# A change to a kernel

A Trainium2 kernel in Tile. Each change is traced through the code before it is run; then its result is given, and at the end why.

## The reference

~~~python
import jax
import jax.numpy as jnp
from jax import lax
import numpy as np
D_MODEL = 1024
BATCH = 1
SEQ = 1024
DEPTH = 1
DEC_BATCH = 1
DEC_SEQ = 64
PAST_LEN = 512
CHUNK = 64
LEFT_CHUNKS = 8
BAND = 512
N_HEADS_SB = 8
N_HEADS_CB = 8
HEAD_DIM = 64
WIDTH_SB = 512
WIDTH_CB = 512
REL_CLIP = 128
Q_BLOCK = 128
EPS = 1e-6
NEG_INF = -1e30
ATTN_SCALE = 0.125
IN_COLS = 6144
SPLIT_POINTS = (512, 1024, 1536, 2048, 2560, 3072, 3584, 4096, 5120)
kernel_name = "hybrid_stickbreak_chunkband_stream_step"
def rms_norm(x, w):
    xf = x.astype(jnp.float32)
    ms = jnp.mean(xf * xf, axis=-1, keepdims=True)
    return (xf * lax.rsqrt(ms + EPS)).astype(x.dtype) * w
def project(x, norm_w, w_in, q_norm_w, k_norm_w):
    h = rms_norm(x, norm_w) @ w_in
    sb_q, sb_k, sb_v, sb_z, cb_q, cb_k, cb_v, cb_z, g_sb, g_cb = jnp.split(h, SPLIT_POINTS, axis=-1)
    lead = x.shape[:-1]
    sb_q = sb_q.reshape(lead + (N_HEADS_SB, HEAD_DIM))
    sb_k = sb_k.reshape(lead + (N_HEADS_SB, HEAD_DIM))
    sb_v = sb_v.reshape(lead + (N_HEADS_SB, HEAD_DIM))
    cb_q = rms_norm(cb_q.reshape(lead + (N_HEADS_CB, HEAD_DIM)), q_norm_w)
    cb_k = rms_norm(cb_k.reshape(lead + (N_HEADS_CB, HEAD_DIM)), k_norm_w)
    cb_v = cb_v.reshape(lead + (N_HEADS_CB, HEAD_DIM))
    return sb_q, sb_k, sb_v, sb_z, cb_q, cb_k, cb_v, cb_z, g_sb, g_cb
def stick_breaking(q, k, v, q_pos, k_pos):
    z = jnp.einsum("bqhd,bkhd->bhqk", q, k).astype(jnp.float32) * ATTN_SCALE
    causal = k_pos[None, :] < q_pos[:, None]
    log_beta = jax.nn.log_sigmoid(z)
    log_keep = jnp.where(causal, jax.nn.log_sigmoid(-z), 0.0)
    suffix = lax.cumsum(log_keep, axis=3, reverse=True) - log_keep
    w = jnp.where(causal, jnp.exp(log_beta + suffix), 0.0)
    return jnp.einsum("bhqk,bkhd->bqhd", w.astype(v.dtype), v)
def band_attention(q, k, v, q_pos, k_pos, rel_bias):
    s = jnp.einsum("...qhd,...khd->...hqk", q, k).astype(jnp.float32) * ATTN_SCALE
    rel = jnp.clip(q_pos[..., :, None] - k_pos[..., None, :], -REL_CLIP, REL_CLIP) + REL_CLIP
    bias = jnp.moveaxis(rel_bias[:, rel], 0, -3).astype(jnp.float32)
    mask = (k_pos >= 0)[..., None, None, :]
    s = jnp.where(mask, s + bias, NEG_INF)
    p = jax.nn.softmax(s, axis=-1).astype(v.dtype)
    return jnp.einsum("...hqk,...khd->...qhd", p, v)
def chunk_band(kv, nc):
    b = kv.shape[0]
    kc = kv.reshape((b, nc, CHUNK) + kv.shape[2:])
    kp = jnp.pad(kc, ((0, 0), (LEFT_CHUNKS, 0), (0, 0), (0, 0), (0, 0)))
    return jnp.concatenate([kp[:, o:o + nc] for o in range(LEFT_CHUNKS + 1)], axis=2)
def merge(x, o_sb, z_sb, o_cb, z_cb, g_sb, g_cb, w_proj_sb, w_proj_cb, w_out):
    lead = x.shape[:-1]
    b_sb = (o_sb.reshape(lead + (WIDTH_SB,)) * jax.nn.silu(z_sb)) @ w_proj_sb
    b_cb = (o_cb.reshape(lead + (WIDTH_CB,)) * jax.nn.silu(z_cb)) @ w_proj_cb
    h = jax.nn.sigmoid(g_sb) * b_sb + jax.nn.sigmoid(g_cb) * b_cb
    return x + h @ w_out
def setup_inputs(seed: int = 0) -> dict:
    key = jax.random.key(seed)
    ks = jax.random.split(key, 14)
    f = jnp.float32
    r = min(BAND, PAST_LEN)
    def nrm(k, shape, scale):
        return jax.random.normal(k, shape, f) * scale
    return {
        "x_prompt": nrm(ks[0], (BATCH, SEQ, D_MODEL), 1.0),
        "x_sample": nrm(ks[1], (DEC_BATCH, DEC_SEQ, D_MODEL), 1.0),
        "cache_sb_k": nrm(ks[2], (DEPTH, DEC_BATCH, PAST_LEN, N_HEADS_SB, HEAD_DIM), 1.0),
        "cache_sb_v": nrm(ks[3], (DEPTH, DEC_BATCH, PAST_LEN, N_HEADS_SB, HEAD_DIM), 1.0),
        "cache_cb_k": nrm(ks[4], (DEPTH, DEC_BATCH, r, N_HEADS_CB, HEAD_DIM), 1.0),
        "cache_cb_v": nrm(ks[5], (DEPTH, DEC_BATCH, r, N_HEADS_CB, HEAD_DIM), 1.0),
        "norm_w": 1.0 + nrm(ks[6], (DEPTH, D_MODEL), 0.05),
        "w_in": nrm(ks[7], (DEPTH, D_MODEL, IN_COLS), D_MODEL ** -0.5),
        "q_norm_w": 1.0 + nrm(ks[8], (DEPTH, HEAD_DIM), 0.05),
        "k_norm_w": 1.0 + nrm(ks[9], (DEPTH, HEAD_DIM), 0.05),
        "rel_bias": nrm(ks[10], (DEPTH, N_HEADS_CB, 2 * REL_CLIP + 1), 0.5),
        "w_proj_sb": nrm(ks[11], (DEPTH, WIDTH_SB, D_MODEL), WIDTH_SB ** -0.5),
        "w_proj_cb": nrm(ks[12], (DEPTH, WIDTH_CB, D_MODEL), WIDTH_CB ** -0.5),
        "w_out": nrm(ks[13], (DEPTH, D_MODEL, D_MODEL), D_MODEL ** -0.5),
    }
def reference(x_prompt, x_sample, cache_sb_k, cache_sb_v, cache_cb_k, cache_cb_v,
              norm_w, w_in, q_norm_w, k_norm_w, rel_bias, w_proj_sb, w_proj_cb, w_out):
    b, t, _ = x_prompt.shape
    tn = x_sample.shape[1]
    p = cache_sb_k.shape[2]
    r = cache_cb_k.shape[2]
    nc = t // CHUNK
    nb = t // Q_BLOCK
    keep = min(BAND, t)
    pos_p = jnp.arange(t)
    qpos_blocks = pos_p.reshape(nb, Q_BLOCK)
    cb_qpos = pos_p.reshape(nc, CHUNK)
    cb_kpos = (jnp.arange(nc)[:, None] - LEFT_CHUNKS) * CHUNK + jnp.arange((LEFT_CHUNKS + 1) * CHUNK)[None, :]
    sb_s_kpos = jnp.arange(p + tn)
    s_qpos = p + jnp.arange(tn)
    cb_s_kpos = p - r + jnp.arange(r + tn)
    y_p, y_s = x_prompt, x_sample
    sb_k_p, sb_v_p, cb_k_p, cb_v_p = [], [], [], []
    sb_k_s, sb_v_s, cb_k_s, cb_v_s = [], [], [], []
    for l in range(DEPTH):
        sq, sk, sv, sz, cq, ck, cv, cz, gs, gc = project(y_p, norm_w[l], w_in[l], q_norm_w[l], k_norm_w[l])
        qb = jnp.moveaxis(sq.reshape(b, nb, Q_BLOCK, N_HEADS_SB, HEAD_DIM), 1, 0)
        o_sb = lax.map(lambda a: stick_breaking(a[0], sk, sv, a[1], pos_p), (qb, qpos_blocks))
        o_sb = jnp.moveaxis(o_sb, 0, 1).reshape(b, t, N_HEADS_SB, HEAD_DIM)
        o_cb = band_attention(cq.reshape(b, nc, CHUNK, N_HEADS_CB, HEAD_DIM),
                              chunk_band(ck, nc), chunk_band(cv, nc),
                              cb_qpos, cb_kpos, rel_bias[l])
        o_cb = o_cb.reshape(b, t, N_HEADS_CB, HEAD_DIM)
        y_p_next = merge(y_p, o_sb, sz, o_cb, cz, gs, gc, w_proj_sb[l], w_proj_cb[l], w_out[l])
        sb_k_p.append(sk)
        sb_v_p.append(sv)
        cb_k_p.append(ck[:, t - keep:])
        cb_v_p.append(cv[:, t - keep:])
        sq2, sk2, sv2, sz2, cq2, ck2, cv2, cz2, gs2, gc2 = project(y_s, norm_w[l], w_in[l], q_norm_w[l], k_norm_w[l])
        k_all = jnp.concatenate([cache_sb_k[l].astype(sk2.dtype), sk2], axis=1)
        v_all = jnp.concatenate([cache_sb_v[l].astype(sv2.dtype), sv2], axis=1)
        o_sb2 = stick_breaking(sq2, k_all, v_all, s_qpos, sb_s_kpos)
        kb = jnp.concatenate([cache_cb_k[l].astype(ck2.dtype), ck2], axis=1)
        vb = jnp.concatenate([cache_cb_v[l].astype(cv2.dtype), cv2], axis=1)
        o_cb2 = band_attention(cq2, kb, vb, s_qpos, cb_s_kpos, rel_bias[l])
        y_s_next = merge(y_s, o_sb2, sz2, o_cb2, cz2, gs2, gc2, w_proj_sb[l], w_proj_cb[l], w_out[l])
        sb_k_s.append(sk2)
        sb_v_s.append(sv2)
        cb_k_s.append(ck2)
        cb_v_s.append(cv2)
        y_p, y_s = y_p_next, y_s_next
    return (y_p, y_s,
            jnp.stack(sb_k_p), jnp.stack(sb_v_p), jnp.stack(cb_k_p), jnp.stack(cb_v_p),
            jnp.stack(sb_k_s), jnp.stack(sb_v_s), jnp.stack(cb_k_s), jnp.stack(cb_v_s))
_drawn_inputs = setup_inputs
def setup_inputs(seed=0):
    import zlib
    import numpy as np
    out = dict(_drawn_inputs(seed))
    spreads = {}
    factors = {'cache_sb_k': 4.589, 'cache_cb_k': 3.275, 'q_norm_w': 8.0, 'rel_bias': 4.11}
    for name, (base, spread) in spreads.items():
        noise = np.random.default_rng([zlib.crc32(name.encode()), seed]).standard_normal(out[name].shape)
        drawn = base * np.exp(spread * noise) if base else spread * noise
        out[name] = jnp.asarray(drawn.astype(out[name].dtype))
    for name, factor in factors.items():
        out[name] = (out[name] * factor).astype(out[name].dtype)
    return out
~~~

## The kernel

This version passes the check below. Parts that the changes do not touch are left out, as marked.

~~~python
from contextlib import ExitStack
import concourse.bass as bass
import concourse.tile as tile
from concourse import mybir
from concourse._compat import with_exitstack
from concourse.masks import make_identity
F32 = mybir.dt.float32
F32R = mybir.dt.float32r
AF = mybir.ActivationFunctionType
OP = mybir.AluOpType
AX = mybir.AxisListType
PS = bass.MemoryType.PSUM
# ... lines 13 to 17 left out
T = NP + NS
# ... lines 19 to 24 left out
HF = T // 2
XC = [(0, 256), (256, HF)]
XO = HF
SW = 576
@with_exitstack
def hybrid_step_kernel(ctx: ExitStack, tc: tile.TileContext, x_prompt, x_sample, c_sbk, c_sbv, c_cbk, c_cbv,
# ... lines 31 to 71 left out
    d_t1 = [dram.tile([128, HF], F32, name=f"d_t1{k}") for k in range(4)]
# ... lines 73 to 140 left out
    def make_t(tm, pool):
        x = lambda s, h, k, c: xhl[s][h][:, k, c * HF:(c + 1) * HF].bitcast(F32)
        t = lambda n, s, k: tm[n][s][:, k, :HF]
# ... lines 144 to 148 left out
        def total(n, k, first, *rest):
            d = pool.tile([128, HF], F32, name="d")
# ... lines 151 to 167 left out
    def fetch(e, pool, name):
        assert e == len(late_d)
        late_d.append(pool.tile([128, HF], F32, name=name, bufs=2))
        SP.dma_start(late_d[e], d_t1[late_x(e)[1]])
    def late_add(e):
        x = lambda s, h, c: xhl[s][h][:, late_x(e)[1], c * XO:c * XO + HF].bitcast(F32)
# ... lines 174 to 180 left out
    def late_put(tm, e):
        n, k = late_x(e)
        hi, lo = (tm[n][s][:, k, :HF] for s in range(2))
        A.activation(hi, late_d[e], AF.Copy)
        lows.append((V, lo, late_d[e], hi))
    psF = ctx.enter_context(tc.tile_pool(name="af", bufs=2, space=PS))
    with ExitStack() as ph:
        sx = ExitStack()
        natx = sx.enter_context(tc.tile_pool(name="natx", bufs=2))
        pn = ph.enter_context(tc.tile_pool(name="pn", bufs=2))
# ... lines 191 to 195 left out
        pad(pn, 64)
        pad(p1, 288)
        pad(p0, 96)
        xs = pn.tile([128, KT, 128], F32R, name="xs", bufs=1)
# ... lines 200 to 224 left out
        half = pn.tile([128, 8], F32, name="half", bufs=1)
        G.memset(half, -0.5)
        wqk = pn.tile([128, 2, 64], F32, name="wqk", bufs=1)
# ... lines 228 to 430 left out
        quad, comb, made, u = {}, {}, {}, {}
# ... lines 432 to 513 left out
        s1t = [pn.tile([128, 4, 256], F32, name=f"made{j}", bufs=1) for j in (3, 2)]
        at, opened = 0, {}
# ... lines 516 to 540 left out
        for i in range(2, nb):
# ... lines 542 to 545 left out
            for ti, t in enumerate(TO):
# ... lines 547 to 558 left out
                if (i, ti) == (3, 2):
                    cache_load("sb")
                if ti in (3, 6):
                    h = ti // 6
                    if i + 1 < nb:
                        W.split((i + 1, h))
                        if i + 2 < nb:
                            load_nat(i + 2, h)
                        elif h == 0:
                            load_quad(0, 1, 1, wpool, "wraw", 2)
                        else:
                            load_quad(0, 0, 1, wpool, "wraw", 2)
                            load_quad(0, 0, 0, natx, "wrawx", 1)
                if (i, ti) in rb_at:
                    make_rb(rb_at.index((i, ti)))
                put_lows()
                if (i, ti) == (nb - 1, 2):
                    for n in (1, 2):
                        made[n] = pn.tile([128, 4, 256], F32, name=f"made{n}", bufs=1)
                    sum_w(made[1], quad[0, 0, 1], quad[0, 1, 1], OP.add)
                    load_quad(0, 1, 0, wpool, "wraw", 2)
                if (i, ti) == (nb - 1, 4):
                    sum_w(made[2], made[1], quad[0, 0, 0], OP.subtract)
                    split_quad(0, made[2])
                if (i, ti) == (nb - 1, 5):
                    sum_w(quad[0, 0, 0], quad[0, 0, 0], quad[0, 0, 1], OP.subtract)
                    split_quad(1, made[1])
                if (i, ti) == (nb - 1, 7):
                    sum_w(quad[0, 1, 0], quad[0, 1, 0], made[2], OP.subtract)
                    load_quad(1, 1, 1, pn, "made1", 1)
                    u[0, "3"] = pn.tile([128, 4, 256], F32, name="made2", bufs=1)
                if (i, ti) == (nb - 1, 8):
                    split_quad(3, quad[0, 0, 1], G)
                    put_lows()
                if (i, ti) in jobs_at:
                    next(tjobs)
                if (i, ti) == (4, 4):
                    cache_load("cb")
                for b, at in (("sb", [(3, 5), (3, 7), (4, 0), (4, 2)]), ("cb", [(4, 8), (5, 1), (5, 3), (5, 5)])):
                    if (i, ti) in at:
                        cache_pair(b, at.index((i, ti)))
                if (i, ti) in ((2, 1), (2, 5)):
                    for s in range(2):
                        h = ti // 4
                        for c in range(2):
                            o = (512, XO + 512)[c]
                            G.tensor_copy(xhl[s][h][:, :, o:o + 32],
                                          xs[:, 4 * h:4 * h + 4, 64 * s + 32 * c:64 * s + 32 * c + 32])
                if (i, ti) == (2, 0):
                    V.tensor_scalar(wqk[:, 0], wqk[:, 0], -0.125, None, op0=OP.mult)
        psB = nu = nd = rw = ws = None
        def bank_of(b, c):
            return (psQ if b == "2" else psB).tile([128, 512], F32, name=f"b{b}{c}")
        def put_v(j, w, half, c, v):
            a, n = half * 512 + c * 256, slice(256 * w, 256 * w + 256)
            both = lambda d, a: d[a:a + 256, n].rearrange("(t q) n -> q t n", q=128)
            v = v.rearrange("p (t n) -> p t n", t=2)
            SP.dma_start(both(VD[j][0], a), v)
            if j == 0:
                SP.dma_start(both(o_sbv_p, a), v)
            elif half:
                SP.dma_start(both(o_cbv_p, a - 512), v)
        def sample(j, h, ws_):
            if h == 0:
                made["a", j] = psF.tile([128, 512], F32, name="acc")[:, :256]
            ps = made["a", j]
            for k in range(4):
                for n in range(2):
                    TE.matmul(ps, xs[:, 4 * h + k], ws_[n][:, k], start=h == k == n == 0, stop=h == n == 1 and k == 3)
            if h:
                put_s(j, 1, fold(nu.tile([128, 512], F32, name="o")[0:64], ps))
        half_of = lambda h, c: (lambda s, k, tt: xhl[s][h][:, k, c * XO + tt * 128:c * XO + tt * 128 + 128])
        sum_of = lambda n: (lambda s, k, tt: tms[n][s][:, k, tt * 128:tt * 128 + 128])
        LEFT = {1: sum_of(1), 2: sum_of(0), 6: half_of(1, 1), 4: sum_of(2), 5: sum_of(3)}
        ORDER = [(0, 1), (0, 2), (0, 6), (0, 0), (1, 2), (1, 1), (1, 6), (0, 4), (1, 0), (1, 4), (1, 5), (0, 5)]
        BANKS = {0: "2", 1: "3", 2: "1", 4: "3", 5: "2", 6: "1", 7: "3", 9: "2"}
        u[0, "2"], banks = s1t[0], {}
        def evac_p(j, s, c, ps):
            two = lambda v: v[:, 2 * c:2 * c + 2].rearrange("p t n -> p (t n)")
            if s < 3:
# ... lines 639 to 645 stand in the diff
            nonlocal psB, nu, nd, rw, ws
            put_lows()
            if at[0] == 0:
                post_nat(*pend.pop(0))
            if at == (0, 1):
                norm_nat(*raw1)
                pend.append(raw1[:3])
                for e in range(2):
                    fetch(e, tq, "d")
            elif at == (0, 2):
                load_quad(1, 0, 1, wpool, "wraw", 2)
                split_quad(2, quad[0, 1, 0])
            elif at == (0, 3):
                sample(0, 0, comb[3])
                late_add(0)
            elif at == (1, 0):
                assert not pend
                p1x.close()
                open_t((2,))
                pst.close()
                psB = sx.enter_context(tc.tile_pool(name="a2p", bufs=1, space=PS))
                late_put(tms, 0)
            elif at == (1, 1):
                fetch(2, tq, "d")
                p1hx.close()
                rw = rwx.enter_context(tc.tile_pool(name="rw", bufs=1, side="right"))
                nu = ph.enter_context(tc.tile_pool(name="nu", bufs=2))
                nd = ndx.enter_context(tc.tile_pool(name="nd", bufs=2))
                load_quad(1, 0, 0, rw, "r00", 1)
                load_quad(1, 1, 0, rw, "r10", 1)
                for n in "23":
                    u[1, n] = nd.tile([128, 4, 256], F32, name="u" + n, bufs=1)
                SP.dma_start(u[1, "2"][:].rearrange("p t n -> p (t n)"), d_s1)
            elif at == (1, 2):
                late_add(1)
                late_put(tms, 1)
            elif at == (1, 3):
                for n in (1, 2):
                    made[n] = rw.tile([128, 4, 256], F32, name=f"r{n}", bufs=1)
                sum_w(made[1], quad[1, 0, 1], quad[1, 1, 1], OP.add)
                split_quad(4, made[1])
                fetch(3, tq, "d")
                late_add(2)
                late_put(tms, 2)
            elif at == (2, 1):
                sum_w(made[2], made[1], quad[1, 0, 0], OP.subtract)
                split_quad(5, made[2])
                late_add(3)
                late_put(tms, 3)
                for e in (4, 5):
                    fetch(e, nd, "dl")
            elif at == (4, 0):
                sum_w(quad[1, 1, 0], quad[1, 1, 0], made[2], OP.subtract)
                split_quad(6, quad[1, 1, 0])
                late_add(4)
            elif at == (4, 2):
                for e in (6, 7):
                    fetch(e, tq, "d")
                late_add(5)
            elif at == (5, 1):
                split_quad(7, quad[0, 0, 0])
            elif at == (5, 3):
                made[3] = natx.tile([128, 4, 256], F32, name="wrawx", bufs=1)
                sum_w(made[3], quad[1, 0, 0], quad[1, 0, 1], OP.subtract)
            elif at == (6, 0):
                rwx.close()
                open_t((3,))
                late_put(tms, 4)
                split_quad(8, quad[1, 0, 1])
            elif at == (6, 1):
                late_put(tms, 5)
            elif at == (6, 2):
                split_quad(9, made[3])
                late_add(6)
                late_put(tms, 6)
            elif at == (7, 0):
                split_quad(10, quad[1, 1, 1])
                load_quad(0, 1, 1, wpool, "wraw", 2)
                late_add(7)
                late_put(tms, 7)
            elif at == (7, 3):
                load_raw(0)
            elif at == (9, 1):
                split_quad(11, quad[0, 1, 1])
# ... lines 730 to 735 stand in the diff
                ndx.close()
                ws = sx.enter_context(tc.tile_pool(name="ws", bufs=3, side="right"))
                presum(1)
                prep(1, V)
        rwx, ndx = ExitStack(), ExitStack()
        for q, (j, s) in enumerate(ORDER):
            if s == 0:
                if j:
                    sample(j, 0, comb[q])
                continue
            wh, wl = comb[q]
            for c in range(2):
                for tt in range(2):
                    part((q, 2 * c + tt))
                    if tt == 0 and s != 5:
                        banks[j, s, c] = bank_of(BANKS[q], c)
                    ps = banks[j, 4 if s == 5 else s, c]
                    o = ps[:, 256 * tt:256 * tt + 256]
                    for k in range(4):
                        for e, (xe, w) in enumerate(((0, wh), (1, wh), (0, wl))):
                            TE.matmul(o, LEFT[s](xe, k, 2 * c + tt), w[:, k], start=s != 5 and k == e == tt == 0,
                                      stop=k == 3 and e == 2, skip_group_check=True)
                evac_p(j, s, c, ps)
            if s == 5:
                sample(j, 1, comb[q])
        assert not list(tjobs)
    with ExitStack() as ph:
        up = ph.enter_context(tc.tile_pool(name="a2u", bufs=3))
        LEAD, HB = 5, 4
        later = []
        def soon(n, f):
            later.append([n, f])
        def step():
            for e in later[:]:
                e[0] -= 1
                if e[0] < 0:
                    later.remove(e)
                    e[1]()
        def stores(pair, half, c, src, dst):
            a, b = XC[c]
            for o, n0, n in pieces(half * HF + a, half * HF + b):
                pair(dst[..., n0:n0 + n], src[..., o:o + n])
        def emit(i, w, half, c, src, ps):
            kind, _, arg = pairs[i]
            n = XC[c][1] - XC[c][0]
            plain = lambda d, s: SP.dma_start(d, s)
            if kind in ("sig", "silu", "copy"):
                sg = up.tile([128, 2, 288], F32R, name="hl", bufs=HB)[:, 0].bitcast(F32)
                A.activation(sg[:, :n], src[:, :n], AF.Copy if kind == "copy" else AF.Sigmoid)
                if kind == "silu":
                    V.tensor_tensor(out=sg[:, :n], in0=sg[:, :n], in1=src[:, :n], op=OP.mult)
                soon(0, lambda: stores(plain, half, c, sg[:, :n], arg[w][:]))
                return
            h = up.tile([128, 2, 288], F32R, name="hl", bufs=HB)
            A.activation(h[:, 0, :n], src[:, :n], AF.Copy)
            V.tensor_tensor(out=h[:, 1, :n], in0=src[:, :n], in1=h[:, 0, :n].bitcast(F32), op=OP.subtract)
            p = arg + w
            dst = (d_kT if kind == "k" else d_qT)["sb"][p]
            soon(0, lambda: stores(rdma, half, c, h[:, :, :n], dst[:]))
            if kind == "q":
                return
            kf = src
            if ps:
                kf = up.tile([128, 288], F32, name="kf", bufs=2)
                V.tensor_copy(kf[:, :n], src[:, :n])
            def out():
                pt = psF.tile([128, 512], F32, name="acc")
                ko = up.tile([128, 256], F32, name="ko", bufs=4)
                cols = slice(p * 128, (p + 1) * 128)
                a = half * 512 + c * 256
                for t in range(2):
                    TE.transpose(pt[:, t * 128:(t + 1) * 128], kf[:, t * 128:(t + 1) * 128], ident)
                if c:
                    TE.transpose(pt[:32, 256:384], kf[:, 256:288], ident)
                    kos = up.tile([32, 128], F32, name="kos", bufs=4)
                    A.activation(kos, pt[:32, 256:384], AF.Copy)
                    SP.dma_start(o_sbk_s[32 * half:32 * half + 32, cols], kos)
                A.activation(ko, pt[:, :256], AF.Copy)
                SP.dma_start(o_sbk_p[a:a + 256, cols].rearrange("(t q) c -> q t c", q=128),
                             ko[:].rearrange("p (t c) -> p t c", c=128))
# ... lines 816 to 849 left out
        right = [lambda s: xhl[s][0][:, :, 0:HF], lambda s: tms[1][s], lambda s: tms[0][s],
                 lambda s: xhl[s][1][:, :, 0:HF], lambda s: tms[2][s], lambda s: tms[3][s],
                 lambda s: xhl[s][1][:, :, HF:T]]
# ... lines 853 to 905 left out
    psT = att.enter_context(tc.tile_pool(name="at", bufs=2, space=PS))
# ... lines 907 to 1462 left out
    def load_ow(n, pool, name, bufs=None):
# ... lines 1464 to 1489 left out
        elif s in (4, 6):
# ... lines 1491 to 1710 left out
~~~

## The check

Each version is built for the chip and then run in the instruction-level simulator with its race detector on. The run must end, and the outputs must be finite and agree with the reference within bounds. A version can fail by a data race, a semaphore race, a deadlock, NaN or inf, wrong values, a read of memory that it has not written, or a refusal by the build. The simulator fills memory that was never written with NaN and refuses most reads of bytes that still belong to an earlier tile. Tile gives a tile its slot at its first write; tiles of one tag take their slots in the order in which the code first writes them, while other ready work may be reordered; a deadlock over slots is found when the kernel is built.

## Change 1, to the kernel above

~~~diff
--- before.py
+++ after.py
@@ -639,7 +639,12 @@
                 for e in ((s,) if j == 0 else (1, 2) if s == 1 else ()):
                     V.tensor_tensor(out=two(u[j, "23"[e - 1]]), in0=banks[j, e, c], in1=two(u[j, "2"]), op=OP.add)
                 return
-            v = nd.tile([128, HF], F32, name="dl")[:, :512] if (j, s) == (1, 4) else nu.tile([128, 512], F32, name="o")[:]
+            if (j, s) == (1, 4):
+                v = nd.tile([128, HF], F32, name="dl")[:, :512]
+            elif s != 5 or j:
+                v = nu.tile([128, 512], F32, name="o")[:]
+            else:
+                v = made[c + 1][:, 0:2].rearrange("p t n -> p (t n)")
             V.tensor_tensor(out=v, in0=ps, in1=two(u[j, "2" if s == 5 else "3"]), op=OP.add)
             put_v(j, 0 if s == 6 else 1, 0 if s == 5 else 1, c, v)
         def part(at):
@@ -730,6 +735,9 @@
             elif at == (9, 2):
                 load_raw(1)
                 load_raw(2)
+            elif at == (10, 1):
+                for n in (1, 2):
+                    made[n] = pn.tile([128, 4, 256], F32, name=f"made{n}", bufs=1)
             elif at == (10, 2):
                 prep(0)
             elif at == (11, 0):
~~~

### Trace

1. Hunk 1, in `evac_p`: the evacuation tile `v` for (j, s) == (0, 5) moves from `nu` tag "o" to `made[c + 1][:, 0:2].rearrange("p t n -> p (t n)")`, a [128, 512] F32 view. (1, 4) keeps "dl"; the other cases keep "o". Hunk 2, in `part`: at (10, 1) `made[1]` and `made[2]` are rebound to new `pn` tiles of tags "made1" and "made2", bufs=1, [128, 4, 256] F32.

2. Which trips reach the new branch? `ORDER[11]` is (0, 5), the only entry with j == 0 and s == 5. `evac_p(0, 5, c, ps)` runs for c = 0, 1, after `part((11, 0))`, `part((11, 1))` and so on. `part((10, 1))` runs earlier: q = 10 is (1, 5), s != 0, so its loop calls `part((10, 2 * c + tt))` with c = 0, tt = 1. The name binding is in time.

3. Is `made` rebound between (10, 1) and q = 11? The printed branches after it are (10, 2) `prep(0)`, and (11, 0) and beyond, partly shown: `ndx.close()`, `ws`, `presum(1)`, `prep(1, V)`. `made[1]` and `made[2]` were last set at (1, 3) as `rw` tiles; `rwx.close()` at (6, 0) released those, so the rebinding is what avoids a closed pool. Bodies of `prep` and `presum` are left out.

4. Shapes: `two(v)` of u gives [128, 512], `made[n][:, 0:2]` is 2 x 256 contiguous, so 512. `put_v` then does `v.rearrange("p (t n) -> p t n", t=2)` on an AP, as it does for `nd.tile(...)[:, :512]`. For a view made by merging adjacent dims, the split is again plain. VectorE in0 is PSUM, in1 SBUF, output SBUF F32: one PSUM input, legal.

5. Who owns the "made1" and "made2" slots? Earlier writers: at (nb - 1, 2) `pn.tile(... name=f"made{n}", bufs=1)` for n = 1, 2; at (nb - 1, 7) `load_quad(1, 1, 1, pn, "made1", 1)` puts `quad[1, 1, 1]` in "made1", and `u[0, "3"] = pn.tile(..., name="made2", bufs=1)`. So the slots hold quad[1,1,1] and u[0,"3"] until their last accesses.

6. Last use of `quad[1, 1, 1]`: `sum_w(made[1], quad[1, 0, 1], quad[1, 1, 1], OP.add)` at (1, 3), then `split_quad(10, quad[1, 1, 1])` at (7, 0). Split lows may be deferred through `lows`, flushed by `put_lows()` at the head of every `part`. All precede (10, 1) in code.

7. Last use of `u[0, "3"]`: for j = 0, in `evac_p` s < 3, `u[j, "23"[e - 1]]` is written with e = s, so s = 2 writes u[0, "3"], at q = 1. Later reads: `in1=two(u[j, "2" if s == 5 else "3"])`. For j = 0: s = 6 at q = 2 reads "3"; s = 4 at q = 7 reads "3"; s = 5 at q = 11 reads "2". Thus u[0, "3"] ends at q = 7, before its successor's first write at q = 11.

8. Does the (0, 5) sum read its own output's slot? `u[0, "2"]` is `s1t[0]`, and `s1t = [pn.tile(..., name=f"made{j}", bufs=1) for j in (3, 2)]`, so `s1t[0]` is tag "made3". `s1t[1]` is "made2", allocated before the (nb - 1, 2) tile and superseded there. Output "made2" therefore differs from in1 "made3".

9. Could slot waiting deadlock? The new tiles' first writes are the q = 11 adds, after every reader of the old tenants in program order; the DMA readers in `put_v` depend on the adds. `pn` belongs to `ph`, still open through the loop, and the DMAs from `made[c + 1]` finish before the slot is reused by the next phase's pools, by Tile's release.

10. Does any later code take tags "made1"/"made2" or "o" with an ordering assumption? `sample(0 or 1, 1, ...)` at s == 5 calls `nu.tile(..., name="o")`, with bufs=2, unaffected by two fewer tenants. `presum(1)` and `prep(...)` are unseen; they might use `made[...]`, and the printed lines do not show it. The new names add no space: same tags, same 4 KiB shape, bufs=1.

11. `made[c + 1][:, 0:2]` leaves half of each tile unwritten: does anything read it? `put_v` takes `v` only, 512 columns, so no unwritten bytes reach DRAM. For j = 0, `put_v(0, 1, 0, c, v)` sends to `VD[0][0]` and `o_sbv_p` as before.

12. Forecast: no fault survives. The riskiest access is the add into "made2" where u[0, "3"] lived; `"2" if s == 5 else "3"` closes it, with `ORDER` putting (0, 4) at q = 7. The remaining doubt lies in unseen helpers. A pass is expected.

Verdict before the run: it passes the check (chance of passing: 86 in 100).

### Result

The version passed the check.

## Why change 1 passed

A near version gave wrong values:

~~~text
output 0 (1, 1024, 1024): relative error 1.460e+00 (under 2e-2 is asked for); farthest at (0, 857, 698): -15.48537826538086 for -0.10730209946632385
output 1 (1, 64, 1024): relative error 1.161e-06 (under 2e-2 is asked for); farthest at (0, 37, 846): 0.7142395377159119 for 0.7142308950424194
output 2 (1, 1, 1024, 8, 64): relative error 7.265e-07 (under 2e-2 is asked for); farthest at (0, 0, 466, 6, 4): 2.2818121910095215 for 2.2818048000335693
output 3 (1, 1, 1024, 8, 64): relative error 7.217e-07 (under 2e-2 is asked for); farthest at (0, 0, 216, 6, 48): -2.4039013385772705 for -2.4039082527160645
[cut]
~~~

From that version to this one:

~~~diff
--- before.py
+++ after.py
@@ -642,5 +642,5 @@
             if (j, s) == (1, 4):
                 v = nd.tile([128, HF], F32, name="dl")[:, :512]
-            elif s < 5 or j:
+            elif s != 5 or j:
                 v = nu.tile([128, 512], F32, name="o")[:]
             else:
~~~

The new `else` writes through the names `made[1]` and `made[2]`, so it is safe only when they hold nothing still needed. `elif s != 5 or j:` leaves (0, 5) alone to the `else`, at q = 11. There `at == (10, 1)` has rebound both to `pn` tags "made1" and "made2". Their old tenants are finished: `quad[1, 1, 1]` is split at (7, 0), and `u[0, "3"]` is read last by (0, 4) at q = 7. The (0, 5) add reads `u[0, "2"]`, tag "made3".

The near version's `s < 5 or j` also sends (0, 6), at q = 2, into the `else`. By then (1, 3) has bound both names to `rw` tiles, and (2, 1) has put a weight sum in `made[2]`. The c = 1 evacuation overwrites its first two k slices. At (4, 0) `sum_w(quad[1, 1, 0], quad[1, 1, 0], made[2], OP.subtract)` reads them, and `split_quad(6, quad[1, 1, 0])` likely feeds `comb[6]`, used for (1, 6), which writes the half starting at row 512. Output 0 is farthest off at row 857, while outputs 1 to 3 agree, which fits. The rule comes from the code: ordered accesses do not save a value that is overwritten before its last reader.

On a chip. No chip run of this version is shown, and a pass in the simulator leaves that open.

The trace in hindsight. The forecast was right. Steps 2 and 3 decide it: (0, 5) is reached only at q = 11, after the rebinding at (10, 1). Steps 6 to 8 close the old tenants; recounted, (0, 2) at q = 1 writes `u[0, "3"]`, and (0, 6) at q = 2 and (0, 4) at q = 7 read it. Step 1 notes that other cases keep "o" but does not test what (0, 6) would destroy otherwise; the near run shows that. Step 9 relied on Tile's release at the phase end, and step 10 left `presum` and `prep` open as unseen; the pass settles both for the checker.

To carry over. When a branch starts reusing tiles through a rebindable name, list every (loop index, case) that takes the branch, and for each one find what the name holds then and who reads it later.
